# Placement of matmul operand halves and split weights inside their SBUF slots

A Trainium2 kernel in Tile, reviewed for correctness before it was run.

## The reference

~~~python
import jax, jax.numpy as jnp
from jax import lax
import numpy as np
D_MODEL = 1024
BATCH = 1
SEQ = 2048
DEPTH = 1
DEC_BATCH = 1
DEC_SEQ = 64
PAST_LEN = 512
CHUNK = 64
D_PLE = 256
D_A = 1024
CONV_W = 3
H_B = 8
K_B = 128
V_B = 128
D_B = H_B * V_B
SPLIT_SIZES = (D_A, D_A, D_A, D_A, H_B * K_B, H_B * K_B, D_B, D_B, D_MODEL, D_MODEL)
N_IN = 4 * D_A + 2 * H_B * K_B + 2 * D_B + 2 * D_MODEL
EPS = 1e-6
QK_SCALE = K_B ** -0.5
kernel_name = 'hybrid_shortconv_hgrn2_stream_step'
def rms_norm(x, g):
    xf = x.astype(jnp.float32)
    y = xf * lax.rsqrt(jnp.mean(xf * xf, axis=-1, keepdims=True) + EPS) * g.astype(jnp.float32)
    return y.astype(x.dtype)
def split_cols(z):
    out, off = [], 0
    for s in SPLIT_SIZES:
        out.append(z[..., off:off + s])
        off += s
    return out
def causal_conv3(u_ext, w):
    T = u_ext.shape[1] - (CONV_W - 1)
    out = w[0] * u_ext[:, 0:T]
    for j in range(1, CONV_W):
        out = out + w[j] * u_ext[:, j:j + T]
    return out
def hgrn2_block(S, q, k, v, logf):
    L = q.shape[1]
    b = jnp.cumsum(logf, axis=1)
    ref = b[:, (L - 1) // 2][:, None]
    qe = q * jnp.exp(b - ref)
    ke = k * jnp.exp(ref - b)
    causal = jnp.tril(jnp.ones((L, L), dtype=bool))
    att = jnp.where(causal, jnp.einsum('bthk,bshk->bhts', qe, ke), 0.0)
    o = jnp.einsum('bhts,bshv->bthv', att, v) + jnp.einsum('bthk,bhkv->bthv', q * jnp.exp(b), S)
    b_last = b[:, -1]
    S_new = jnp.exp(b_last)[..., None] * S + jnp.einsum('bshk,bshv->bhkv', k * jnp.exp(b_last[:, None] - b), v)
    return S_new, o
def hgrn2_scan(S0, q, k, v, logf):
    B, T = q.shape[0], q.shape[1]
    if T <= CHUNK:
        return hgrn2_block(S0, q, k, v, logf)
    n = T // CHUNK
    def to_chunks(a):
        return jnp.moveaxis(a.reshape((B, n, CHUNK) + a.shape[2:]), 1, 0)
    def step(S, xs):
        return hgrn2_block(S, xs[0], xs[1], xs[2], xs[3])
    S_fin, o = lax.scan(step, S0, (to_chunks(q), to_chunks(k), to_chunks(v), to_chunks(logf)))
    o = jnp.moveaxis(o, 0, 1).reshape(B, T, H_B, V_B)
    return S_fin, o
def encoder_layer(x, p, conv_hist, S0, lb, w_in, conv_w, g_pre, g_onorm, w_a_out, w_b_out, w_o,
                  g_post, g_ple, w_ple_gate, w_ple_proj):
    B, T = x.shape[0], x.shape[1]
    h = rms_norm(x, g_pre)
    proj = jnp.einsum('btd,dn->btn', h, w_in)
    vA, bA, cA, zA, q, f, iv, zB, gA, gB = split_cols(proj)
    u = cA * vA
    u_ext = jnp.concatenate([conv_hist.astype(u.dtype), u], axis=1)
    conv = causal_conv3(u_ext, conv_w)
    yA = jnp.einsum('btc,cd->btd', jax.nn.silu(zA) * bA * conv, w_a_out)
    new_conv = u_ext[:, -(CONV_W - 1):]
    fg = lb + (1.0 - lb) * jax.nn.sigmoid(f.astype(jnp.float32))
    logf = jnp.log(fg).reshape(B, T, H_B, K_B)
    kk = (1.0 - fg).reshape(B, T, H_B, K_B)
    qq = (jax.nn.silu(q.astype(jnp.float32)) * QK_SCALE).reshape(B, T, H_B, K_B)
    vv = iv.astype(jnp.float32).reshape(B, T, H_B, V_B)
    S_new, o = hgrn2_scan(S0.astype(jnp.float32), qq, kk, vv, logf)
    o = o * lax.rsqrt(jnp.mean(o * o, axis=-1, keepdims=True) + EPS)
    o = (o.reshape(B, T, D_B) * g_onorm.astype(jnp.float32)).astype(x.dtype)
    yB = jnp.einsum('btc,cd->btd', o * jax.nn.silu(zB), w_b_out)
    merged = jax.nn.sigmoid(gA) * yA + jax.nn.sigmoid(gB) * yB
    out = jnp.einsum('btd,de->bte', merged, w_o)
    x = x + rms_norm(out, g_post)
    gate = jax.nn.sigmoid(jnp.einsum('btd,de->bte', rms_norm(x, g_ple), w_ple_gate))
    x = x + jnp.einsum('btp,pd->btd', p.astype(x.dtype), w_ple_proj) * gate
    return x, new_conv, S_new
def setup_inputs(seed: int = 0) -> dict:
    key = jax.random.key(seed)
    ks = jax.random.split(key, 20)
    nrm = jax.random.normal
    f32 = jnp.float32
    return {
        'x_prompt': nrm(ks[0], (BATCH, SEQ, D_MODEL), f32),
        'x_sample': nrm(ks[1], (DEC_BATCH, DEC_SEQ, D_MODEL), f32),
        'state_conv': nrm(ks[2], (DEPTH, DEC_BATCH, CONV_W - 1, D_A), f32),
        'state_hgrn': 0.5 * nrm(ks[3], (DEPTH, DEC_BATCH, H_B, K_B, V_B), f32),
        'p_prompt': nrm(ks[4], (DEPTH, BATCH, SEQ, D_PLE), f32),
        'p_sample': nrm(ks[5], (DEPTH, DEC_BATCH, DEC_SEQ, D_PLE), f32),
        'w_in': nrm(ks[6], (DEPTH, D_MODEL, N_IN), f32) * D_MODEL ** -0.5,
        'conv_w': nrm(ks[7], (DEPTH, CONV_W, D_A), f32) * CONV_W ** -0.5,
        'lb_raw': 0.1 * nrm(ks[8], (DEPTH + 1, H_B * K_B), f32),
        'g_pre': 1.0 + 0.05 * nrm(ks[9], (DEPTH, D_MODEL), f32),
        'g_onorm': 1.0 + 0.05 * nrm(ks[10], (DEPTH, D_B), f32),
        'w_a_out': nrm(ks[11], (DEPTH, D_A, D_MODEL), f32) * D_A ** -0.5,
        'w_b_out': nrm(ks[12], (DEPTH, D_B, D_MODEL), f32) * D_B ** -0.5,
        'w_o': nrm(ks[13], (DEPTH, D_MODEL, D_MODEL), f32) * D_MODEL ** -0.5,
        'g_post': 1.0 + 0.05 * nrm(ks[14], (DEPTH, D_MODEL), f32),
        'g_ple': 1.0 + 0.05 * nrm(ks[15], (DEPTH, D_MODEL), f32),
        'w_ple_gate': nrm(ks[16], (DEPTH, D_MODEL, D_MODEL), f32) * D_MODEL ** -0.5,
        'w_ple_proj': nrm(ks[17], (DEPTH, D_PLE, D_MODEL), f32) * D_PLE ** -0.5,
    }
def reference(x_prompt, x_sample, state_conv, state_hgrn, p_prompt, p_sample, w_in, conv_w, lb_raw,
              g_pre, g_onorm, w_a_out, w_b_out, w_o, g_post, g_ple, w_ple_gate, w_ple_proj):
    lbs = jnp.cumsum(jax.nn.softmax(lb_raw.astype(jnp.float32), axis=0), axis=0)
    xp, xs = x_prompt, x_sample
    conv_p, hgrn_p, conv_s, hgrn_s = [], [], [], []
    for i in range(DEPTH):
        layer_w = (w_in[i], conv_w[i], g_pre[i], g_onorm[i], w_a_out[i], w_b_out[i], w_o[i],
                   g_post[i], g_ple[i], w_ple_gate[i], w_ple_proj[i])
        zero_conv = jnp.zeros((xp.shape[0], CONV_W - 1, D_A), xp.dtype)
        zero_S = jnp.zeros((xp.shape[0], H_B, K_B, V_B), jnp.float32)
        xp, cp, sp = encoder_layer(xp, p_prompt[i], zero_conv, zero_S, lbs[i], *layer_w)
        xs, cs, ss = encoder_layer(xs, p_sample[i], state_conv[i], state_hgrn[i], lbs[i], *layer_w)
        conv_p.append(cp)
        hgrn_p.append(sp)
        conv_s.append(cs)
        hgrn_s.append(ss)
    new_conv_prompt = jnp.stack(conv_p)
    new_hgrn_prompt = jnp.stack(hgrn_p)
    new_conv_sample = jnp.stack(conv_s)
    new_hgrn_sample = jnp.stack(hgrn_s)
    return (xp, xs, new_conv_prompt, new_hgrn_prompt, new_conv_sample, new_hgrn_sample)
_drawn_inputs = setup_inputs
def setup_inputs(seed=0):
    import zlib
    import numpy as np
    out = dict(_drawn_inputs(seed))
    spreads = {}
    factors = {'g_ple': 8.0}
    for name, (base, spread) in spreads.items():
        noise = np.random.default_rng([zlib.crc32(name.encode()), seed]).standard_normal(out[name].shape)
        drawn = base * np.exp(spread * noise) if base else spread * noise
        out[name] = __import__('jax').numpy.asarray(drawn.astype(out[name].dtype))
    for name, factor in factors.items():
        out[name] = (out[name] * factor).astype(out[name].dtype)
    return out
~~~

## The kernel before

This version passed the check below.

Parts that the change does not touch are left out, as marked.

~~~python
from contextlib import ExitStack, contextmanager, nullcontext
from functools import partial
from itertools import islice, zip_longest
import concourse.bass as bass
import concourse.tile as tile
from concourse import mybir
from concourse.masks import make_identity
from concourse._compat import with_exitstack
F32 = mybir.dt.float32
F32R = mybir.dt.float32r
I32 = mybir.dt.int32
AF = mybir.ActivationFunctionType
ALU = mybir.AluOpType
PSUM = bass.MemoryType.PSUM
DRAM = bass.MemoryType.DRAM
P = 128
D = 1024
KB = D // P
KH = KB // 2
NH = 8
CH = 64
SEQ = 2048
DEC = 64
TOK = SEQ + DEC
PLE = 256
EPS = 1e-6
QK_SCALE = 128 ** -0.5
VA, BA, CA, ZA, QQ, FF, IV, ZB, GA, GB = range(10)
W_A, W_B, W_O, W_G = 80, 88, 96, 104
SIZES = (768, 704, 640)
CUT = 1408
BN = max(SIZES)
HN = BN // 2
RING = 48
HALVES = 8
SWAP = 2
LEAD = 7
def plan():
    out, t0 = [], 0
    for size in SIZES:
        runs, groups = [], []
        for lo, hi, sample in ((0, CUT, False), (CUT, CUT + DEC, True), (CUT + DEC, TOK, False)):
            a, b = max(lo, t0) - t0, min(hi, t0 + size) - t0
            if a < b:
                runs.append((a, b - a, sample))
                for o in range(a, b, 2 * CH):
                    groups.append(dict(off=o, len=min(2 * CH, b - o), sample=sample, first=t0 + o == 0, end=o + 2 * CH >= b))
        npair = sum(g["len"] == 2 * CH for g in groups)
        turn = len(groups)
        assert all(g["len"] == 2 * CH for g in groups[:npair]) and (turn == npair or turn == npair + 1 == 2 * SWAP + 2)
        parts = [groups[i : i + 4] for i in range(0, turn, 4)]
        halves = [dict(t0=t0 + o, off=o, n=size // 2) for o in (0, size // 2)]
        out.append(dict(t0=t0, n=size, runs=runs, npair=npair, turn=turn, parts=parts, groups=groups, segs=halves, last=t0 + size == TOK))
        t0 += size
    return out
PRODUCTS = (
# ... lines 57 to 64 left out
IN_TURN = (
# ... lines 66 to 68 left out
IN_TURN_LATE = (
# ... lines 70 to 89 left out
):
    nc = tc.nc
    V, A, G, T, SP = nc.vector, nc.scalar, nc.gpsimd, nc.tensor, nc.sync
    blocks = plan()
    NPART = max(len(b["parts"]) for b in blocks)
    const = ctx.enter_context(tc.tile_pool(name="const", bufs=1))
    wp = ctx.enter_context(tc.tile_pool(name="wp", bufs=4))
    ring = ctx.enter_context(tc.tile_pool(name="ring", bufs=RING))
    small = ctx.enter_context(tc.tile_pool(name="small", bufs=4))
    dram = ctx.enter_context(tc.tile_pool(name="dram", bufs=1, space=DRAM))
    psg = ctx.enter_context(tc.tile_pool(name="psg", bufs=5, space=PSUM))
    psa = ctx.enter_context(tc.tile_pool(name="psa", bufs=3, space=PSUM))
    uid = [0]
    def nm(s):
        uid[0] += 1
        return f"{s}_{uid[0]}"
# ... lines 106 to 113 left out
    def sized(bl, steps):
        while True:
# ... lines 116 to 120 left out
            yield made
    def hn():
        return width[0] // 2
    def rt(n=0, dt=F32):
        t = ring.tile([P, BN], dt, tag="r", name=nm("r"))
        return t if n is None else t[:, : n or width[0]]
    def hf(n=0):
        return ring.tile([P, HN], F32, tag="hf", name=nm("hf"), bufs=HALVES)[:, : n or hn()]
    def ps_attn():
        return psa.tile([P, 512], F32, tag="pa", name=nm("pa"))
    def ps_gemm():
        return psg.tile([P, 512], F32, tag="pg", name=nm("pg"))[:, : hn()]
    def spill(kind, j):
        return dram.tile([P, BN], F32, tag=f"{kind}{j}", name=nm(kind), bufs=2)[:, : width[0]]
# ... lines 135 to 139 left out
    ident = const.tile([P, P], F32, tag="ident", name="ident")
    make_identity(nc, ident)
    mhalf = const.tile([P, 1], F32, tag="mhalf", name="mhalf")
    V.memset(mhalf, -0.5)
    vec = const.tile([P, 9, KB], F32, tag="vec", name="vec")
    g_pre, g_on, g_post, g_ple = (vec[:, i, :] for i in range(4))
    cw = [vec[:, 4 + i, :] for i in range(3)]
    caus = const.tile([P, CH], I32, tag="caus", name="caus")
    caus2 = const.tile([P, 2 * SWAP, CH], I32, tag="caus2", name="caus2")
    keep = const.tile([P, BN], F32, tag="keep", name="keep")
    atts = [
        const.tile([P, max(len(b["parts"][i]) for b in blocks if i < len(b["parts"])), P], F32, tag=f"att{i}", name=f"att{i}") for i in range(NPART)
    ]
    lbt = const.tile([P, 4, KB], F32, tag="lbt", name="lbt")
    lb, omlb, nomlb, tmp = (lbt[:, i, :] for i in range(4))
    lb0, lb1 = vec[:, 7, :], vec[:, 8, :]
    hist_p = const.tile([P, KB, 2], F32, tag="histp", name="hist_p")
    hist_s = const.tile([P, KB, 2], F32, tag="hists", name="hist_s")
# ... lines 158 to 174 left out
    def lower_bounds():
# ... lines 176 to 184 left out
        V.tensor_scalar(nomlb, lb, 1.0, -1.0, ALU.mult, ALU.add)
    def split(src, hi, lo):
        return A.copy(hi, src).ins, V.tensor_tensor(lo, src, hi.bitcast(F32), ALU.subtract).ins
    def split_rt(src):
        hi, lo = rt(dt=F32R), rt(dt=F32R)
        split(src, hi, lo)
        return hi, lo
    def load_raw(src):
        raw = wp.tile([P, 4, P], F32, tag="raw", name=nm("raw"), bufs=5)
        SP.dma_start(raw, src)
        return raw
    lows, turn, stores = {}, [0], [SP]
    def low_tile():
        turn[0] += 1
        if turn[0] % 7 in (1, 3, 5):
            return sum_tile(F32R)
        return wp.tile([P, 4, P], F32R, tag="lo", name=nm("lo"))
    def sum_tile(dt=F32):
        return wp.tile([P, 4, P], dt, tag="s", name=nm("s"), bufs=3)
    def used_later(idx, part):
        if GA * 8 <= idx < GB * 8 + KB - 2:
            return part in ("S1", "S2", "S3", "S4")
        if idx in (GB * 8 + KB - 1, IV * 8):
            return part != 0 and (part != 1 or idx >= GA * 8)
        if idx < GA * 8:
            return part != 1
        if W_B <= idx < W_O:
            return part == 1 and idx - W_B >= KH
        return True
    def split_w(raw, key=None, spread=False, among_sums=False):
        hi = wp.tile([P, 4, P], F32R, tag="hi", name=nm("hi"))
        if spread:
            lo = low_tile()
            split(raw, hi, lo)
            return hi, lo
        if key in lows:
            lo = wp.tile([P, 4, P], F32R, tag="lo", name=nm("lo")) if among_sums else low_tile()
            A.copy(hi, raw)
            SP.dma_start(lo.bitcast(F32), lows[key])
            return hi, lo
        lo = wp.tile([P, 4, P], F32R, tag="lo", name=nm("lo"))
        split(raw, hi, lo)
        if key is not None and used_later(*key):
            lows[key] = dram.tile([P, 4, P], F32, tag=f"lo{key}", name=nm("low"), bufs=1)
            stores[0].dma_start(lows[key], lo.bitcast(F32))
        return hi, lo
    def load_w(idx, anew=()):
        parts = []
        for half_ in range(2):
            raw = load_raw(w_blk[idx, half_])
            with tc.high_priority():
                parts.append(split_w(raw, None if half_ in anew else (idx, half_)))
        return parts
    last, hooks, copies, adds, evicted, freed, powers = [None], [], [None], [None], [], [], []
    def placed():
        return tc.issue_after(last[0]) if last[0] is not None else nullcontext()
    def paced(dma):
        tc.add_manual_dep(
            dma.ins, last[0].name, mybir.DependencyInfo(mybir.DependencyClass.Sync, mybir.DependencyReason.DATA), reason="paced"
        )
    def behind_all(marks):
        order = ExitStack()
        for ins in marks:
            order.enter_context(tc.issue_after(ins))
        return order
    def hook():
# ... lines 251 to 259 left out
    def keep_sum(name, i1, s):
        if i1 == GB * 8 + KB - 2:
            return split_w(s)
        sums.setdefault(i1, {})[name] = dram.tile([P, 4, P], F32, tag=f"{name}_{i1}", name=nm(name), bufs=1)
        stores[0].dma_start(sums[i1][name], s)
        return split_w(s, (i1, name))
    def kept_w(i1, i2, name, anew=False, spread=False):
        def among(idx, part):
            return part == 1 and idx < GA * 8
        keys = dict(A11=(i1, 0), A12=(i1, 1), A22=(i2, 1))
        if name in keys:
            return split_w(load_raw(w_blk[keys[name]]), None if anew else keys[name], spread or among(*keys[name]))
        return split_w(load_raw(sums[i1][name]), None if name in fresh else (i1, name), name in fresh)
    def combined(i1, i2, first, anew):
        with tc.high_priority():
            if not first:
                return {n: kept_w(i1, i2, n, spread=anew) for _, n, _, _, _ in PRODUCTS}
            a11, a21, a22, a12 = (load_raw(w_blk[i, h]) for i, h in ((i1, 0), (i2, 0), (i2, 1), (i1, 1)))
            out = dict(A11=split_w(a11, (i1, 0), among_sums=True))
            def total(name, x, y, op):
                s = sum_tile()
# ... lines 281 to 285 left out
            s2 = total("S2", s1, a11, ALU.subtract)
            out["A12"] = split_w(a12, (i1, 1), among_sums=True)
            out["A22"] = split_w(a22, (i2, 1), among_sums=True)
            total("S4", a12, s2, ALU.subtract)
            return out
    def prepare_sums(firsts, shared=False, pieces=False):
        def second(i1):
            return i1 + (KH if i1 >= W_A else 1)
        def tile_of(dt=F32):
            return rt(4 * P, dt).rearrange("p (k c) -> p k c", c=P)
        def load(i1):
# ... lines 297 to 301 left out
        def keep_low(key, s):
            lows[key] = dram.tile([P, 4, P], F32, tag=f"lo{key}", name=nm("low"), bufs=1)
# ... lines 304 to 307 left out
        def keep(name, i1, out, x, y, op):
            V.tensor_tensor(out, x, y, op)
            made[i1][name] = dram.tile([P, 4, P], F32, tag=f"{name}_{i1}", name=nm(name), bufs=1)
# ... lines 311 to 347 left out
    def sgroup(i1, i2, hc, sink, first, mid=None, by_k=False, free=False, anew=False):
        w = combined(i1, i2, first or i1 not in sums, anew)
        ps, got = {}, {}
        def product(n, ks):
            bank, block, operand, start, _ = PRODUCTS[n]
            if bank not in ps:
                ps[bank] = ps_gemm()
            hi, lo = w[block]
            for k in ks:
                xhi, xlo = hc[operand][k]
                add = partial(T.matmul, ps[bank], skip_group_check=not start)
                add(hi[:, k, :], xhi, start=start and k == 0, stop=False)
                add(hi[:, k, :], xlo, start=False, stop=False)
                last[0] = add(lo[:, k, :], xhi, start=False, stop=k == KH - 1).ins
        if by_k:
            for k in range(KH):
                for n in range(4):
                    product(n, (k,))
        for n, (bank, _, _, _, stop) in enumerate(PRODUCTS):
            if n >= 4 or not by_k:
                product(n, range(KH))
            if not stop:
                got[n] = hf()
                with tc.high_priority():
                    copied = A.copy(got[n], ps[bank])
                copies[0] = copied.ins
                if n == 2 and mid is not None:
                    mid(copied.ins)
            if n == 3:
                u2 = got[0]
                adds[0] = V.tensor_tensor(u2, u2, ps["b"], ALU.add).ins
            elif n == 4:
                sink(0, 0, ps["a"], None)
            elif n == 5:
                sink(1, 0, u2, ps["c"])
            elif n == 6:
                sink(0, 1, u2, ps["d"])
            if n == 5 + free:
                with behind_all(freed if free else ()):
                    adds[0] = V.tensor_tensor(got[1], got[1], got[2], ALU.add).ins
                    sink(1, 1, u2, got[1])
            hook()
    def half(t, h):
        return t[:, h * hn() : (h + 1) * hn()]
    def whole(x, y):
        if y is None:
            return x
        t = hf()
        freed[:] = [V.tensor_tensor(t, x, y, ALU.add).ins]
        return t
    def into(dst, x, y):
        if y is None:
            A.copy(dst, x)
        else:
            V.tensor_tensor(dst, x, y, ALU.add)
    def plain_group(i1, i2, hs, sink, raws=None, between=None):
        w, ps = {}, {}
        def split_of(c, h):
            key = ((i1, i2)[c], h)
# ... lines 407 to 409 left out
        for c, h in ((0, 0), (1, 0)) if between else ((0, 0), (0, 1), (1, 0), (1, 1)):
            with behind_all(() if between else summed[2] if c else ends[-1]):
                split_of(c, h)
        def add(c, ks):
            for k in ks:
                hi, lo = w[c, k // KH]
                for h in range(2):
                    if (c, h) not in ps:
                        ps[c, h] = ps_gemm()
                    xhi, xlo = hs[k][h]
                    T.matmul(ps[c, h], hi[:, k % KH, :], xhi, start=k == 0, stop=False)
                    T.matmul(ps[c, h], hi[:, k % KH, :], xlo, start=False, stop=False)
                    last[0] = T.matmul(ps[c, h], lo[:, k % KH, :], xhi, start=False, stop=k == KB - 1).ins
        if between:
            for k in range(KB):
                between()
                for c in range(2):
                    if k == 2:
                        with behind_all(ends[2]):
                            split_of(c, 1)
                    with placed():
                        add(c, (k,))
        for c in range(2):
            if not between:
                with placed():
                    add(c, range(KB))
            for h in range(2):
                sink(c, h, ps[c, h], None)
    def narrow(src):
        one = rt(dt=F32R)
        split(src, half(one, 0), half(one, 1))
        return half(one, 0), half(one, 1)
    def operand_of(raw, name, k, late):
        (b11, b12), (b21, b22) = ([half(raw[i], h) for h in range(2)] for i in (k, k + KH))
        if name == ("T1" if late else "T2"):
            V.tensor_tensor(b11, b12, b11, ALU.subtract)
        if name == "T2":
            t = hf()
            V.tensor_tensor(t, b22, b11, ALU.subtract)
            if not late:
                V.tensor_tensor(b12, b22, b12, ALU.subtract)
            out = narrow(t) if late else None
            V.tensor_tensor(b21, b21, t, ALU.subtract)
            return out or narrow(t)
        out = narrow(dict(B11=b11, B21=b21, T3=b12, T4=b21, T1=b11, B22=b22)[name])
        if name == "B22" and late:
            V.tensor_tensor(b12, b22, b12, ALU.subtract)
        return out
    def in_turn(stages, operand, lead=1):
# ... lines 459 to 467 left out
        for i, (st, n) in enumerate(todo):
# ... lines 469 to 472 left out
            for g in range(KH):
# ... lines 474 to 477 left out
                if start:
                    other = what == "u2" and st["order"] is IN_TURN_LATE
                    st["bank"][g] = [ps_attn()[:, : hn()] if other else ps_gemm(), st["bank"].get(g)]
                ps, held = st["bank"][g]
                if what == "u2":
                    st["bank"][g] = held
                add = partial(T.matmul, ps, skip_group_check=not start)
                for k in range(KH):
                    xhi, xlo = xs[k]
                    add(hi[:, k, :], xhi, start=start and k == 0, stop=False)
                    add(hi[:, k, :], xlo, start=False, stop=False)
                    last[0] = add(lo[:, k, :], xhi, start=False, stop=k == KH - 1).ins
                if what == "p1":
                    st["mid"].append(rt())
# ... lines 492 to 505 left out
                        A.copy(p57, ps)
                elif what in ("p5", "p7"):
                    t = hf()
                    with tc.high_priority():
                        A.copy(t, ps)
                    V.tensor_tensor(p57, p57, t, ALU.add)
                    st["sink"](g, 1, 1, u2, p57)
                if lead > 1 or i > 0:
                    prepare(i + lead, g)
                elif g < KH - 2:
                    prepare(1, g + 2)
                hook()
            yield st["idx"], n
    def mm3(ps, w, act, k, c, ks=range(KB)):
        hi, lo = w[k // 4]
        xhi, xlo = act[k]
        T.matmul(ps, hi[:, k % 4, :], xhi[:, c], start=k == ks[0], stop=False)
        T.matmul(ps, hi[:, k % 4, :], xlo[:, c], start=False, stop=False)
        last[0] = T.matmul(ps, lo[:, k % 4, :], xhi[:, c], start=False, stop=k == ks[-1]).ins
    def cols_of(s):
        return slice(s["off"], s["off"] + s["n"])
    def gemm(idx, act, segs, anew=()):
        w = load_w(idx, anew)
        outs = []
        for s in segs:
            ps = ps_gemm()
            for k in range(KB):
                mm3(ps, w, act, k, cols_of(s))
            outs.append(ps)
            hook()
        return outs
    def gemm_late(idxs, act, segs, late):
        ws = [load_w(i) for i in idxs]
        pss = [[ps_gemm() for _ in segs] for _ in idxs]
        ks = [k for k in range(KB) if k != late] + [late]
        for part in (ks[:-1], ks[-1:]):
            with placed() if len(part) == 1 else nullcontext():
                for row, w in zip(pss, ws):
                    for ps, s in zip(row, segs):
                        for k in part:
                            mm3(ps, w, act, k, cols_of(s), ks)
        return pss
    def gemm_by_k(idxs, act, segs, anew=()):
        ws = [load_w(i, anew) for i in idxs]
        pss = [[ps_gemm() for _ in segs] for _ in idxs]
        for k in range(KB):
            for row, w in zip(pss, ws):
                for ps, s in zip(row, segs):
                    mm3(ps, w, act, k, cols_of(s))
            if k % 2:
                hook()
        return pss
    def gemms(idx0, act, segs):
        yield from gemm_late([idx0, idx0 + 1], act, segs, KB - 1)
        for j in range(2, KB):
            yield gemm(idx0 + j, act, segs)
    def tiles_of(n):
        return [(i, min(i * P, n - P)) for i in range((n + P - 1) // P)]
    def rstd_of(ms_ap, out_ap, scale):
        scaled = V.tensor_scalar(out_ap, ms_ap, scale, EPS, ALU.mult, ALU.add).ins
        shape = [out_ap.shape[0], out_ap.shape[1]]
        powers[:] = [G.tensor_tensor(out_ap, out_ap, mhalf[: shape[0], :].to_broadcast(shape), ALU.pow).ins]
        return scaled
    def spread(cols, n):
# ... lines 570 to 574 left out
    def col_rstd(accs, n):
        count = len(tiles_of(n))
        cols = small.tile([P, 2 * count], F32, tag="cols", name=nm("cols"))[:, : len(accs) * count]
        outs = [cols[:, q : q + count] for q in range(0, len(accs) * count, count)]
        for acc, out in zip(accs, outs):
            pc = ps_attn()
            with placed():
# ... lines 582 to 586 left out
    def rms(acc, out, segs):
        cols = col_rstd([acc[:, cols_of(sg)] for sg in segs], segs[0]["n"])
        yield
        for sg, col in zip(segs, cols):
            A.copy(out[:, cols_of(sg)], spread(col, sg["n"]))
        yield
    def sum_squares(j, src, acc, n):
        if j == 0:
            A.activation(acc, src, AF.Square)
        else:
            sq = rt(n)
            A.activation(sq, src, AF.Square)
            V.tensor_tensor(acc, acc, sq, ALU.add)
    def load_x(bl, k):
# ... lines 601 to 603 left out
    def row_rstd(bl, out):
        todo = tiles_of(bl["n"])
        full = bl["n"] // P
        cols = small.tile([P, 2, 6], F32, tag="rows", name=nm("rows"), bufs=1)[:, 0, : len(todo)]
        nxt = []
        for n in range(0, len(todo) + 2, 2):
# ... lines 610 to 615 left out
            for i, xts in now:
                sc = small.tile([P, 2], F32, tag="ss2", name=nm("ss2"), bufs=2)
# ... lines 618 to 627 left out
        row = dram.tile([BN], F32, tag="xrs", name=nm("xrs"), bufs=2)[: bl["n"]]
        G.dma_start(row[: full * P].rearrange("(i p) -> i p", p=P), t[:full])
        if full < len(todo):
            G.dma_start(row[full * P :].unsqueeze(0), t[full : full + 1, (full + 1) * P - bl["n"] :])
        out.append(row)
        yield
    def broadcast(row):
        t = rt()
        G.dma_start(t, row.partition_broadcast(P))
        return t
    def sums_of(hc, pair):
        (b11, b12), (b21, b22) = ([half(x, h) for h in range(2)] for x in pair)
        s, t = rt(), rt()
        V.tensor_tensor(half(s, 0), b12, b11, ALU.subtract)
        V.tensor_tensor(half(s, 1), b22, b12, ALU.subtract)
        V.tensor_tensor(half(t, 0), b22, half(s, 0), ALU.subtract)
        V.tensor_tensor(half(t, 1), b21, half(t, 0), ALU.subtract)
        hi, lo = split_rt(s)
        hc["T3"].append((half(hi, 1), half(lo, 1)))
        hc["T1"].append((half(hi, 0), half(lo, 0)))
        hi, lo = rt(dt=F32R), rt(dt=F32R)
        done = split(t, hi, lo)
        hc["T2"].append((half(hi, 0), half(lo, 0)))
        hc["T4"].append((half(hi, 1), half(lo, 1)))
        return done
    def scaled_x(xk, k, rs):
        return V.scalar_tensor_tensor(xk, xk, g_pre[:, k : k + 1], rs, ALU.mult, ALU.mult)
    def operands(hc, rs, load):
        pair = [load(k) for k in (0, KH)]
        yield
        for i in range(KH):
            for k, xk in zip((i, i + KH), pair):
                scaled_x(xk, k, rs)
            hc["B11"].append(narrow(half(pair[0], 0)))
            yield
            sums_of(hc, pair)
            yield
            hi, lo = split_rt(pair[1])
            hc["B21"].append((half(hi, 0), half(lo, 0)))
            hc["B22"].append((half(hi, 1), half(lo, 1)))
            pair = [load(k) for k in (i + 1, i + 1 + KH)] if i + 1 < KH else None
            yield
    ends, summed = [], []
    def first_operands(hc, rs, xs, hs):
        def sums_with(k):
            hc["B11"].append(hs[k - KH][0])
            hc["B21"].append(hs[k][0])
            hc["B22"].append(hs[k][1])
            summed.append(sums_of(hc, (xs[k - KH], xs[k])))
        for k in range(KB):
            with behind_all(ends[k - 2][1:] if k >= 2 else ()):
                scaled_x(xs[k], k, rs)
            if k < KH:
                tiles = [rt(dt=F32R) for _ in range(2)]
                ends.append([split(half(xs[k], h), half(tiles[h], 0), half(tiles[h], 1)) for h in range(2)][-1])
                hs.append([(half(one, 0), half(one, 1)) for one in tiles])
            else:
                hi, lo = rt(dt=F32R), rt(dt=F32R)
                ends.append(split(xs[k], hi, lo))
                hs.append([(half(hi, h), half(lo, h)) for h in range(2)])
                if k < KB - 2:
# ... lines 689 to 693 left out
    def new_operands():
        return {operand: [] for _, _, operand, _, _ in PRODUCTS}
    def gate_sink(outs, done=None):
        def sink(c, h, x, y):
            if c == 0:
                A.activation(half(outs[0], h), whole(x, y), AF.Sigmoid)
            elif y is None:
                done.append(A.activation(half(outs[1], h), x, AF.Sigmoid).ins)
            else:
                into(half(outs[1], h), x, y)
# ... lines 704 to 719 left out
    def path_a(bl, hc, a, first, extra, ready):
        for j in range(KB):
# ... lines 722 to 726 left out
            if not first:
                for q, hist in zip(pos, hists):
                    G.tensor_copy(u[:, q : q + 2], hist[:, j, :])
            left = {}
            def times_u(h, v):
                for (o, ln, _), q in zip(bl["runs"], pos):
                    lo, hi = max(o, h * hn()), min(o + ln, (h + 1) * hn())
                    if lo < hi:
# ... lines 735 to 770 left out
    def head_prep(bl, hc, hd, first, hs, before):
# ... lines 772 to 804 left out
        qc = small.tile([P, 2, BN // CH], F32, tag="qc", name=nm("qc"))
# ... lines 806 to 873 left out
    def turned(kind, src, out, npair):
# ... lines 875 to 877 left out
        turning[kind] = dram.tile([P, n], F32, tag=f"{kind}{npair}", name=nm(kind), bufs=2)
# ... lines 879 to 926 left out
    def head_attn(ip, gs, d, hd):
# ... lines 928 to 930 left out
        def tile3():
            if mixed or nt == 1:
                return small.tile([P, 2, P], F32, tag="one", name=nm("one"), bufs=3)[:, :nt]
# ... lines 934 to 942 left out
        for i, g in enumerate(gs):
            if g["sample"]:
                cur = small.tile([P, P], F32, tag="s0", name=nm("s0"), bufs=1)
# ... lines 946 to 957 left out
            end = small.tile([P, P], F32, tag="state", name=nm("state"), bufs=NH + 1)
# ... lines 959 to 980 left out
        ms = small.tile([P, 4], F32, tag="ms", name=nm("ms"))
# ... lines 982 to 1006 left out
    def scale_o(d):
# ... lines 1008 to 1010 left out
        if d["turn"] > np_:
            z = d["z"][:, np_ * P : np_ * P + CH].rearrange("q (i a) -> q i a", a=32)
            paced(V.tensor_tensor(z, d["ot"][:, np_, 2:], z, ALU.mult))
    def path_b(bl, hc, first, kept, fills, hs, lead_sums):
        def keep_z(hd, z):
            kept["o", hd] = spill("o", hd)
            G.dma_start(kept["o", hd], z)
        slots, base, d = {}, 0, None
        if not first and not bl["last"]:
            next(fills)
        for hd in range(NH):
# ... lines 1022 to 1028 left out
            piece = partial(next, lead_sums, None)
            def at(slot, *steps):
                slots.setdefault(base + slot, []).extend(s if callable(s) else partial(next, s) for s in steps if s is not None)
            if first:
                late = int(hd == 0)
                at(2 + 2 * late, scores)
                for g in attn:
                    for slot in (6, 11, 14):
                        at(slot + late + (g is attn[1]), g)
                at(4 + late, partial(copy_k, d))
                at(17 + late, partial(turn_o, d))
                at(21 + late, partial(read_o, d))
                at(28 + late, partial(scale_o, d), keep)
                for slot in (4, 10, 16) if hd else (17,):
                    at(slot, piece)
                if hd == NH - 1:
                    for slot in range(22, 94, 6):
                        at(slot, piece)
            else:
                late = 2 * bl["last"]
                at(3, scores)
                at(6 + late, *attn)
                at(8 + late + late // 2, *attn)
                at(11 + late, partial(turn_o, d))
                at(14 + late, partial(read_o, d))
                at(21 + late, partial(scale_o, d), keep)
                if hd == NH - 1:
                    for slot in range(24, 108, 4):
                        at(slot, piece)
            count = 14 + 7 * first if hd + 1 < NH else 1 + max(slots) - base
            for slot in range(base, base + count):
# ... lines 1060 to 1063 left out
    def store_parked(n):
        for _ in range(min(n, len(parked))):
            paced(G.dma_start(*parked.pop(0)))
    def load_p(bl, queue):
        raws = [rt(), rt()]
        for k, raw in enumerate(raws):
            queue.dma_start(raw, p_fm[k * P : (k + 1) * P, bl["t0"] : bl["t0"] + bl["n"]])
        return raws
    def ple(bl, ph, kept, held=None, shared=False, spare=()):
        for j in range(KB):
            if held is not None:
                hi, lo = held[j]
            else:
                raw = wp.tile([P, 4, P], F32, tag="raw", name=nm("raw"), bufs=5)[:, :2, :]
                SP.dma_start(raw, w_ple[j])
                with tc.high_priority():
                    hi = wp.tile([P, 4, P], F32R, tag="hi", name=nm("hi"))[:, :2, :]
                    lo = low_tile()[:, :2, :]
                    A.copy(hi, raw)
                    SP.dma_start(lo.bitcast(F32), lows["p", j])
            t = rt()
            for s in bl["segs"]:
                pp = ps_gemm() if j in spare and s is bl["segs"][1] else ps_attn()[:, : hn()]
                c = cols_of(s)
                for k, (xhi, xlo) in enumerate(ph):
                    T.matmul(pp, hi[:, k, :], xhi[:, c], start=k == 0, stop=False)
                    T.matmul(pp, hi[:, k, :], xlo[:, c], start=False, stop=False)
                    last[0] = T.matmul(pp, lo[:, k, :], xhi[:, c], start=False, stop=k == 1).ins
                with tc.high_priority():
                    if shared and j < 6 and s is bl["segs"][1]:
                        evicted[:] = [V.tensor_copy(t[:, c], pp).ins]
                    else:
                        copied = copies[0] = A.copy(t[:, c], pp).ins
            if bl["last"]:
                kept["p", j] = t
            else:
# ... lines 1100 to 1104 left out
                if not shared:
                    lows["p", j] = dram.tile([P, 2, P], F32, tag=f"lop{j}", name=nm("low"), bufs=1)
# ... lines 1107 to 1110 left out
    def reload(d, pace=False):
        t = rt()
        dma = G.dma_start(t, d)
        if pace:
            paced(dma)
        return t
    def merge_plain(bl, ob, m, kept, mg, extra):
        segs = bl["segs"]
        nxt = reload(kept[GB, 0])
        for j, pss in enumerate(gemms(W_B, ob, segs)):
            sg, nxt = nxt, reload(kept[GB, j + 1]) if j + 1 < KB else None
            for s, ps in zip(segs, pss):
                V.tensor_tensor(sg[:, cols_of(s)], ps, sg[:, cols_of(s)], ALU.mult)
            added = V.tensor_tensor(sg, sg, m[j], ALU.add)
            mg.append(sg)
            if j in (1, 4):
                with behind_all((added.ins,)):
                    next(extra)
            yield
    def merge_in_turn(a, kept, mg, first):
# ... lines 1131 to 1162 left out
        ], loads, ob, m
    def out_in_turn(mg, xo, last):
        stage = dict(idx=W_O, order=IN_TURN if last else IN_TURN_LATE, raw=mg, anew=("A11", "A12") if last else ())
        if last:
            xo.extend(rt() for _ in range(KB))
        def sink(g, c, h, x, y):
            if not last and c == 0 and h == 0:
                xo.append(rt())
            into(half((xo if last or c == 0 else stage["mid"])[g + c * KH * last], h), x, y)
        stage["sink"] = sink
        return stage
    def final_norm(bl, xo, kept, take, early):
        segs = bl["segs"]
        acc2, xks = None, []
        stored = iter(range(0 if bl["last"] else KB))
        def store(n):
            for i in islice(stored, n):
                kept["x", i] = spill("x", i)
                paced(G.dma_start(kept["x", i], xo[i]))
        def fetch():
            j = len(xks)
            if j < KB:
                xks.append(rt())
                paced(G.dma_start(xks[j], x_fm[j * P : (j + 1) * P, bl["t0"] : bl["t0"] + bl["n"]]))
        acc = rt()
        for i in range(KB):
            sum_squares(i, xo[(i + KH) % KB if bl["last"] else i], acc, width[0])
            if i % 2:
                yield
# ... lines 1192 to 1213 left out
        for j in range(KB):
            store(1)
            while len(ts) < min(j + 1 + early, KB):
                i = len(ts)
                ts.append(rt())
                V.scalar_tensor_tensor(ts[i], xo[i], g_ple[:, i : i + 1], rs2, ALU.mult, ALU.mult)
            take(j, ts[j])
            yield
    def split_h(h2, j, t):
        h2.append(split_rt(t))
    def keep_h(kept, j, t):
        kept["h", j] = spill("h", j)
        paced(G.dma_start(kept["h", j], t))
    def ask_h(kept, held):
        for j in range(KB):
            t = rt(dt=F32R)
            paced(G.dma_start(t.bitcast(F32), kept["h", j]))
            held.append(t)
            yield
    def split_held(held):
        for j in range(KB):
            hi = rt(dt=F32R)
            split(held[j].bitcast(F32), hi, held[j])
            held[j] = hi, held[j]
            yield
    def final_gate(bl, h2, kept, by_k=False):
        segs = bl["segs"]
        for j in range(KB):
            if by_k and j < 2:
                both = gemm_by_k([W_G, W_G + 1], h2, segs) if j == 0 else both
                pss = both[j]
            else:
                pss = gemm(W_G + j, h2, segs)
            xj, pj, t = reload(kept["x", j]), reload(kept["p", j]), rt()
            for s, ps in zip(segs, pss):
                A.activation(t[:, cols_of(s)], ps, AF.Sigmoid)
            V.tensor_tensor(t, pj, t, ALU.mult)
# ... lines 1251 to 1253 left out
    def gate_in_turn(bl, h2, xs, kept):
        def sink(g, c, h, x, y):
# ... lines 1256 to 1261 left out
            t0 = bl["segs"][h]["t0"]
            (SP if (c, h) == (0, 1) and g >= 2 else G).dma_start(y_fm[j * P : (j + 1) * P, t0 : t0 + hn()], v)
        return dict(idx=W_G, order=IN_TURN, raw=h2, anew=(), sink=sink)
    def spread_out(*plans):
        def steps(todo):
# ... lines 1267 to 1269 left out
        for counts in zip_longest(*(plan for _, plan in plans), fillvalue=0):
            todo = [(gen, n) for (gen, _), n in zip(plans, counts) if n]
            hooks.append(partial(steps, todo) if todo else None)
    kepts = [{} for _ in blocks]
# ... lines 1274 to 1276 left out
    with tc.high_priority():
# ... lines 1278 to 1280 left out
        rows, xs, w1 = [], [], {}
        places = [(s["t0"] + o, q * 512) for s in blocks[0]["segs"] for _, o in tiles_of(hn()) for q in range(2)]
        def ask_ple(*js):
            for j in js:
# ... lines 1285 to 1328 left out
    ss = small.tile([P, 2, 6], F32, tag="rows", name="rows", bufs=1)
# ... lines 1330 to 1492 left out
def kernel(**inputs):
# ... lines 1494 to 1521 left out
    args = {k: nc.dram_tensor(k, a.shape, mybir.dt.from_np(a.dtype), kind="ExternalInput").ap() for k, a in arrays.items()}
    args |= {k: nc.dram_tensor(k, s, F32, kind="ExternalOutput").ap() for k, s in outs.items()}
# ... lines 1524 to 1532 left out
~~~

## The change

The change controls where the split float32r operands and weights start inside their SBUF slots. An operand tile is now viewed as two halves at a fixed pitch of 384 columns, and a per-block table gives the start offset of both halves. The `hi`, `lo` and `s` weight tiles grow to 576 columns, so that 512 columns can start at 0 or 32 depending on the block width. Arithmetic, slot counts and issue order are meant to stay as they were.

~~~diff
--- before.py
+++ after.py
@@ -32,8 +32,10 @@
 BN = max(SIZES)
 HN = BN // 2
 RING = 48
 HALVES = 8
+OPERANDS_AT = dict(zip((n // 2 for n in SIZES), (0, 32, 32)))
+WEIGHTS_AT = dict(zip((n // 2 for n in SIZES), ((0, 0), (0, 0), (0, 32))))
 SWAP = 2
 LEAD = 7
 def plan():
     out, t0 = [], 0
@@ -197,11 +199,15 @@
     def low_tile():
         turn[0] += 1
         if turn[0] % 7 in (1, 3, 5):
             return sum_tile(F32R)
-        return wp.tile([P, 4, P], F32R, tag="lo", name=nm("lo"))
+        return weights("lo")
+    def weights(tag, dt=F32R, bufs=4):
+        t = wp.tile([P, 576], dt, tag=tag, name=nm(tag), bufs=bufs)
+        at = WEIGHTS_AT[hn()][tag != "hi"]
+        return t[:, at : at + 4 * P].rearrange("p (k c) -> p k c", c=P)
     def sum_tile(dt=F32):
-        return wp.tile([P, 4, P], dt, tag="s", name=nm("s"), bufs=3)
+        return weights("s", dt, 3)
     def used_later(idx, part):
         if GA * 8 <= idx < GB * 8 + KB - 2:
             return part in ("S1", "S2", "S3", "S4")
         if idx in (GB * 8 + KB - 1, IV * 8):
@@ -211,19 +217,19 @@
         if W_B <= idx < W_O:
             return part == 1 and idx - W_B >= KH
         return True
     def split_w(raw, key=None, spread=False, among_sums=False):
-        hi = wp.tile([P, 4, P], F32R, tag="hi", name=nm("hi"))
+        hi = weights("hi")
         if spread:
             lo = low_tile()
             split(raw, hi, lo)
             return hi, lo
         if key in lows:
-            lo = wp.tile([P, 4, P], F32R, tag="lo", name=nm("lo")) if among_sums else low_tile()
+            lo = weights("lo") if among_sums else low_tile()
             A.copy(hi, raw)
             SP.dma_start(lo.bitcast(F32), lows[key])
             return hi, lo
-        lo = wp.tile([P, 4, P], F32R, tag="lo", name=nm("lo"))
+        lo = weights("lo")
         split(raw, hi, lo)
         if key is not None and used_later(*key):
             lows[key] = dram.tile([P, 4, P], F32, tag=f"lo{key}", name=nm("low"), bufs=1)
             stores[0].dma_start(lows[key], lo.bitcast(F32))
@@ -387,9 +393,16 @@
                     adds[0] = V.tensor_tensor(got[1], got[1], got[2], ALU.add).ins
                     sink(1, 1, u2, got[1])
             hook()
     def half(t, h):
-        return t[:, h * hn() : (h + 1) * hn()]
+        return t[:, h, :] if len(t.shape) == 3 else t[:, h * hn() : (h + 1) * hn()]
+    def operand_tile():
+        t = ring.tile([P, BN], F32R, tag="r", name=nm("r")).rearrange("p (h c) -> p h c", h=2)
+        at = OPERANDS_AT[hn()]
+        return t[:, :, at : at + hn()]
+    def split_pair(src):
+        hi, lo = operand_tile(), operand_tile()
+        return hi, lo, split(src.rearrange("p (h c) -> p h c", h=2), hi, lo)
     def whole(x, y):
         if y is None:
             return x
         t = hf()
@@ -435,9 +448,9 @@
                     add(c, range(KB))
             for h in range(2):
                 sink(c, h, ps[c, h], None)
     def narrow(src):
-        one = rt(dt=F32R)
+        one = operand_tile()
         split(src, half(one, 0), half(one, 1))
         return half(one, 0), half(one, 1)
     def operand_of(raw, name, k, late):
         (b11, b12), (b21, b22) = ([half(raw[i], h) for h in range(2)] for i in (k, k + KH))
@@ -517,12 +530,12 @@
                 hook()
             yield st["idx"], n
     def mm3(ps, w, act, k, c, ks=range(KB)):
         hi, lo = w[k // 4]
-        xhi, xlo = act[k]
-        T.matmul(ps, hi[:, k % 4, :], xhi[:, c], start=k == ks[0], stop=False)
-        T.matmul(ps, hi[:, k % 4, :], xlo[:, c], start=False, stop=False)
-        last[0] = T.matmul(ps, lo[:, k % 4, :], xhi[:, c], start=False, stop=k == ks[-1]).ins
+        xhi, xlo = (x[:, c.start // hn(), :] if len(x.shape) == 3 else x[:, c] for x in act[k])
+        T.matmul(ps, hi[:, k % 4, :], xhi, start=k == ks[0], stop=False)
+        T.matmul(ps, hi[:, k % 4, :], xlo, start=False, stop=False)
+        last[0] = T.matmul(ps, lo[:, k % 4, :], xhi, start=False, stop=k == ks[-1]).ins
     def cols_of(s):
         return slice(s["off"], s["off"] + s["n"])
     def gemm(idx, act, segs, anew=()):
         w = load_w(idx, anew)
@@ -641,13 +654,12 @@
         V.tensor_tensor(half(s, 0), b12, b11, ALU.subtract)
         V.tensor_tensor(half(s, 1), b22, b12, ALU.subtract)
         V.tensor_tensor(half(t, 0), b22, half(s, 0), ALU.subtract)
         V.tensor_tensor(half(t, 1), b21, half(t, 0), ALU.subtract)
-        hi, lo = split_rt(s)
+        hi, lo, _ = split_pair(s)
         hc["T3"].append((half(hi, 1), half(lo, 1)))
         hc["T1"].append((half(hi, 0), half(lo, 0)))
-        hi, lo = rt(dt=F32R), rt(dt=F32R)
-        done = split(t, hi, lo)
+        hi, lo, done = split_pair(t)
         hc["T2"].append((half(hi, 0), half(lo, 0)))
         hc["T4"].append((half(hi, 1), half(lo, 1)))
         return done
     def scaled_x(xk, k, rs):
@@ -661,9 +673,9 @@
             hc["B11"].append(narrow(half(pair[0], 0)))
             yield
             sums_of(hc, pair)
             yield
-            hi, lo = split_rt(pair[1])
+            hi, lo, _ = split_pair(pair[1])
             hc["B21"].append((half(hi, 0), half(lo, 0)))
             hc["B22"].append((half(hi, 1), half(lo, 1)))
             pair = [load(k) for k in (i + 1, i + 1 + KH)] if i + 1 < KH else None
             yield
@@ -1076,9 +1088,9 @@
             else:
                 raw = wp.tile([P, 4, P], F32, tag="raw", name=nm("raw"), bufs=5)[:, :2, :]
                 SP.dma_start(raw, w_ple[j])
                 with tc.high_priority():
-                    hi = wp.tile([P, 4, P], F32R, tag="hi", name=nm("hi"))[:, :2, :]
+                    hi = weights("hi")[:, :2, :]
                     lo = low_tile()[:, :2, :]
                     A.copy(hi, raw)
                     SP.dma_start(lo.bitcast(F32), lows["p", j])
             t = rt()
@@ -1225,15 +1237,15 @@
         kept["h", j] = spill("h", j)
         paced(G.dma_start(kept["h", j], t))
     def ask_h(kept, held):
         for j in range(KB):
-            t = rt(dt=F32R)
-            paced(G.dma_start(t.bitcast(F32), kept["h", j]))
+            t = operand_tile()
+            paced(G.dma_start(t.bitcast(F32), kept["h", j].rearrange("p (h c) -> p h c", h=2)))
             held.append(t)
             yield
     def split_held(held):
         for j in range(KB):
-            hi = rt(dt=F32R)
+            hi = operand_tile()
             split(held[j].bitcast(F32), hi, held[j])
             held[j] = hi, held[j]
             yield
     def final_gate(bl, h2, kept, by_k=False):
~~~

## The check

The check is the build for the chip, then a run in the instruction-level simulator with its race detector on. The run must end, and the outputs must be finite and agree with the reference within bounds. The ways it can end:

A. it passes
B. a data race: two accesses to the same memory (SBUF, PSUM or DRAM) that nothing orders, a PSUM bank conflict among them
C. a semaphore race: a wait that different increments can meet, or an increment or clear that is not ordered with a wait and can change what the wait sees
D. deadlock or hang: instructions wait on each other for ever, whether the build finds the cycle, the simulator stops, or the run times out
E. NaN or inf turns up in an output or on the way
F. wrong values: finite, but they differ from the reference by more than the check allows
G. a read of memory that was never written or still holds another tile's data, or an access out of bounds
H. the build refuses the kernel: no space, an operand or instruction that the hardware rules do not allow, or a check of the builder such as low-precision accumulation
I. the chip stops the program with an error

## The review, before the run

**SBUF space (least trusted).** Only the `wp` tiles grow. `hi` has 4 slots, `lo` 4 and `s` 3, and each goes from 2048 to 2304 bytes per partition. That adds 11 × 256 = 2816 bytes.

The total from the visible allocations, with small tiles padded to 32 bytes, is:
- Ring: 48 × 3072 + 8 × 1536 = 159744.
- `wp`: 5 × 2048 + 8 × 2304 + 3 × 2304 = 35584.
- `const`: about 8512, counting `keep` at 3072 and the two `att` tiles at 2048 and 1024.
- `small`: about 8960, counting `state` at 9 × 512 and `one` at 3 × 1024.

The sum is about 212800. The Trainium skill's SBUF page gives 224 KiB less 16 KiB of descriptor scratch, so about 212992. It fits with little to spare. An allocation of a few hundred bytes in the omitted lines would not fit.

**Bounds inside the slots.**
- `t[:, :, at : at + hn()]` in a 384-column half covers 0..384, 32..384 and 32..352 for the three widths.
- `t[:, at : at + 4 * P]` ends at 544 at most, within 576.
- Both tables are keyed by 384, 352 and 320, the values of `hn()` for the three sizes. `WEIGHTS_AT[hn()][tag != "hi"]` indexes a pair with a bool, which is legal.

**Producers and consumers of the three-dimensional tiles.**
- `narrow` and `sums_of` pass everything through `half`, which returns `t[:, h, :]`, shape [P, hn]. `sgroup` and `in_turn` therefore see the operand shapes they saw before.
- In `operands`, `pair[1]` is split by `split_pair` and stored through `half`.
- `split_pair` returns the tuple of `split` third, so `summed.append(sums_of(...))` still holds two instructions for `behind_all(summed[2])`.
- `ask_h` and `split_held` leave whole three-dimensional tiles in `held`. Their visible consumer is `final_gate`, through `gemm` or `gemm_by_k` into `mm3`.
- `mm3` picks `x[:, c.start // hn(), :]`. `cols_of` starts at 0 or `size // 2`, so the index is 0 or 1. `ps_gemm` already needed `hn()` to equal the segment length, so the width in force is correct.
- `ple` still indexes `xhi[:, c]`. No changed line makes its operands three-dimensional, and `split_rt` and `rt` remain flat.

**DMA shapes.** `kept["h", j].rearrange("p (h c) -> p h c", h=2)` is [P, 2, hn], as is the destination. The partition stays in dim 0 and the inner run is contiguous. In `split_w`, weight low parts go [P, 4, P] to [P, 4, P] in both directions.

**Uninitialised or stale bytes.** Gaps before and after the views are never written. Every reader uses the same view as its writer, so the gaps are never read.

**Ordering and slots.** Each `operand_tile()` takes one `r` slot exactly where `rt(dt=F32R)` did. `weights` keeps bufs of 4, 4 and 3. First writes keep their order, and `paced`, `placed` and `behind_all` are untouched. No new wait cycle or unordered pair appears. The in-place `split(held[j].bitcast(F32), hi, held[j])` uses identical views for source and low part, as before.

**PSUM.** Five plus three banks are unchanged. The start and stop flags in `mm3` are the same; only the moving operand's view differs.

**Operand rules.** Offsets of 32 elements are 128 bytes, so float32 alignment holds. Matmul moving and stationary views stay unit-step. ScalarE and VectorE see a [P, 2, hn] pattern with a pitch of 384, within free-dimension steps. `bitcast` is between equal element sizes.

**Numerics.** The high part and residual are computed as before, with the same three products.

What is left is the thin space margin, and the chance that an omitted line uses a held operand as a flat tile.

A 0.82, B 0.02, C 0.01, D 0.03, E 0.01, F 0.02, G 0.02, H 0.06, I 0.01

Forecast: A

## The result

The version passed the check. It also gave the right result on a Trainium2 chip.

## Which parts matter

Each of these was run through the same check:

- the change without its part at lines 439 to 524 (from `one = rt(dt=F32R)`) of the kernel before: was refused by the build ("IndexError: slice (Some(0), Some(352), None) for dimension 1 is out of range [0, 2] for [128, 2, 352] /   line 120, in sized: made = next(steps) /   line 1255, in final_gate: both = gemm_by_k([W_G, W_G + 1], h2, segs) if j == 0 else both")
- the change without its part at lines 1080 to 1235 (from `hi = wp.tile([P, 4, P], F32R, tag="hi", name=nm("hi"))[:, :2, :]`) of the kernel before: passed the check

## Why

The change moves views inside slots and leaves slot counts and the order in which the code writes its instructions alone. It holds because every view stays inside its slot and each reader takes the view that its writer used.

**Bounds.** `operand_tile` rearranges the full tile of `BN` = 768 columns, so each half has a pitch of 384. The views then cover 0..384, 32..384 and 32..352 for `hn()` of 384, 352 and 320. The middle case ends exactly at the pitch, so a larger offset there would leave the half. Rearranging after a cut to the current width would have given a pitch of 352, where 32 + 352 does not fit (not run). For weights, `t[:, at : at + 4 * P]` ends at 544 at most, inside 576.

**Matmul operands.** This is the place a run decides. The held tiles built by `ask_h` and `split_held` are now three-dimensional, and `final_gate` hands them whole to `gemm_by_k`. With the part covering `narrow` and `mm3` left out, the build refused with `slice (Some(0), Some(352), None) for dimension 1 is out of range [0, 2] for [128, 2, 352]`, at `both = gemm_by_k([W_G, W_G + 1], h2, segs)`. The old `xhi[:, c]` put a column range on the half index. The 352 in the message marks the 704-column block.

The new `x[:, c.start // hn(), :]` maps starts 0 and `size // 2` to 0 and 1 as long as `hn()` is half the block's width. The message shows `final_gate` stepped through `sized`, whose body is left out, and the slice end 352 and the shape [128, 2, 352] agree there. `narrow` could have stayed flat as far as `half` is concerned, since `half` accepts both ranks; that was not run on its own.

**Flat and three-dimensional tiles side by side.** `first_operands` still builds flat tiles with `rt(dt=F32R)` and cuts them with `half`. With the part at lines 1080 to 1235 left out, `ask_h` and `split_held` make flat held tiles again, and the check still passed. So `mm3` works with either rank, and that part is needed for placement, not for correctness. Changing only one of `ask_h` and `split_held` would have mixed ranks inside `split(held[j].bitcast(F32), hi, held[j])` (not run).

**Source and destination of the split.** `split_pair` views the flat source at pitch `hn()` and the destination at pitch 384. Both are [P, 2, hn], so element (h, c) meets its own partner. `kept["h", j].rearrange("p (h c) -> p h c", h=2)` does the same for the reload. In the in-place split, source and low part are the same view, as before.

**Gaps.** The columns outside each view are not written through that tile, though in a reused slot they can hold an earlier tile's bytes. The simulator fills never-written memory with NaN and refuses most reads of bytes that still belong to an earlier tile. The check passed, which fits views that do not touch the gaps.

**Order and slots.** Each `operand_tile()` takes one `r` slot where `rt(dt=F32R)` did. `weights` keeps 4, 4 and 3 buffers for `hi`, `lo` and `s`. `split` still returns two instructions, and `split_pair` passes them on as its third value, so `behind_all(summed[2])` receives what it did before.

**Space.** The weight tiles grow by 11 × 256 = 2816 bytes per partition. The build accepted that. The exact room left is not shown.

The evidence does not say whether the offsets help speed, nor which placements matter. No run shows a wrong half index.

## On a chip

This version also gave the right result on a Trainium2 chip, so for the run made there correctness is not left open. A simulator pass alone would not have said whether the new offsets make anything faster on the chip, and nothing shown measures that. That the shifted starts are legal agrees with the Trainium skill's SBUF page, whose rule for an operand's start is element-size alignment, and 32 float32 columns are 128 bytes.

## The review in hindsight

The forecast was right. The step that decided it was following the held tiles into `mm3`: "`mm3` picks `x[:, c.start // hn(), :]`. `cols_of` starts at 0 or `size // 2`, so the index is 0 or 1." The run with that part left out failed on exactly this path, through `final_gate` and `gemm_by_k`.

The review put its least trust in SBUF space, where the build found no trouble. Its sum of about 212800 bytes left little room for omitted allocations, so keeping a share on H was fair. One gap: it did not say that `first_operands` still makes flat tiles beside the three-dimensional ones. The rank test in `half` covers that case.

## What to carry to other kernels

When a tile gains a dimension so that its parts can be placed, follow it to every consumer that receives it whole, because an old column slice then lands on the new dimension. Here the build refused the kernel when the matmul helper kept its old slice, and the check passed when the held tiles went back to flat, since `mm3` accepts both ranks. Check offset plus length against the pitch for every size, and add up the slot growth times the buffer count against the space left.
